# A change to a kernel

A Trainium2 kernel in raw Bass for eight cores. Each change is traced through the code before it is run; then its result is given, and at the end why.

## The inputs

From the reference program:

~~~python
D_MODEL = 2048
BATCH = 4
SEQ = 2048
DEPTH = 1
DEC_BATCH = 128
DEC_SEQ = 8
PAST_LEN = 16384
PAGE_SIZE = 128
MIX_WIDTH = D_MODEL
GLA_WIDTH = MIX_WIDTH // 2
GMLP_WIDTH = MIX_WIDTH - GLA_WIDTH
GLA_HEADS = 4
GLA_DV = GLA_WIDTH // GLA_HEADS
GLA_DK = GLA_DV // 2
GLA_KEY_WIDTH = GLA_HEADS * GLA_DK
GLA_GATE_RANK = 16
GLA_TAU = 16.0
GLA_CHUNK = 64
GMLP_GROUPS = 8
GMLP_GROUP_DIM = GMLP_WIDTH // GMLP_GROUPS
GMLP_CHUNK = 128
D_FF = -(-8 * D_MODEL // (3 * 256)) * 256
PLE_DIM = 256
EPS = 1e-6
IN_SIZES = (GLA_KEY_WIDTH, GLA_KEY_WIDTH, GLA_WIDTH, GLA_WIDTH, GLA_GATE_RANK, GMLP_WIDTH, GMLP_WIDTH)
IN_WIDTH = sum(IN_SIZES)
kernel_name = 'hybrid_gla_gmlp_step'
def setup_inputs(seed: int = 0) -> dict:
    key = jax.random.key(seed)
    ks = jax.random.split(key, 26)
    def nrm(k, shape, scale):
        return jax.random.normal(k, shape, jnp.float32) * scale
    def gain(k, shape):
        return 1.0 + nrm(k, shape, 0.02)
    return {
        'x_prompt': nrm(ks[0], (BATCH, SEQ, D_MODEL), 1.0),
        'x_sample': nrm(ks[1], (DEC_BATCH, DEC_SEQ, D_MODEL), 1.0),
        'state_gla': nrm(ks[2], (DEPTH, DEC_BATCH, GLA_HEADS, GLA_DK, GLA_DV), 0.3),
        'p_prompt': nrm(ks[3], (DEPTH, BATCH, SEQ, PLE_DIM), 1.0),
        'p_sample': nrm(ks[4], (DEPTH, DEC_BATCH, DEC_SEQ, PLE_DIM), 1.0),
        'g_mix': gain(ks[5], (DEPTH, D_MODEL)),
        'w_in': nrm(ks[6], (DEPTH, D_MODEL, IN_WIDTH), D_MODEL ** -0.5),
        'w_a2': nrm(ks[7], (DEPTH, GLA_GATE_RANK, GLA_KEY_WIDTH), GLA_GATE_RANK ** -0.5),
        'b_a': nrm(ks[8], (DEPTH, GLA_KEY_WIDTH), 0.1),
        'g_gla_norm': gain(ks[9], (DEPTH, GLA_HEADS, GLA_DV)),
        'g_gmlp_ln': gain(ks[10], (DEPTH, GMLP_WIDTH)),
        'b_gmlp_ln': nrm(ks[11], (DEPTH, GMLP_WIDTH), 0.02),
        'w_s': nrm(ks[12], (DEPTH, GMLP_GROUPS, GMLP_CHUNK, GMLP_CHUNK), 0.5 * GMLP_CHUNK ** -0.5),
        'b_s': 1.0 + nrm(ks[13], (DEPTH, GMLP_GROUPS, GMLP_CHUNK), 0.1),
        'g_gmlp_out': gain(ks[14], (DEPTH, GMLP_WIDTH)),
        'w_out': nrm(ks[15], (DEPTH, MIX_WIDTH, D_MODEL), MIX_WIDTH ** -0.5),
        'g_ffn': gain(ks[16], (DEPTH, D_MODEL)),
        'w_ffn_in': nrm(ks[17], (DEPTH, D_MODEL, 2 * D_FF), D_MODEL ** -0.5),
        'w_ffn_out': nrm(ks[18], (DEPTH, D_FF, D_MODEL), D_FF ** -0.5),
        'w_ple': nrm(ks[19], (DEPTH, PLE_DIM, D_MODEL), PLE_DIM ** -0.5),
        'g_ple': gain(ks[20], (DEPTH, D_MODEL)),
        'g_ple_gate': gain(ks[21], (DEPTH, D_MODEL)),
        'w_ple_gate': nrm(ks[22], (DEPTH, D_MODEL, D_MODEL), D_MODEL ** -0.5),
        'g_final': gain(ks[23], (D_MODEL,)),
    }
~~~

## The kernel

This version passes the check below. Parts that the changes do not touch are left out, as marked.

~~~python
import numpy as np
import concourse.bass as bass
import concourse.mybir as mybir
from concourse.bass_utils import run_bass_kernel_spmd
from contextlib import ExitStack
F32 = mybir.dt.float32
BF16 = mybir.dt.bfloat16
AF = mybir.ActivationFunctionType
ALU = mybir.AluOpType
AX = mybir.AxisListType
D = 2048
NT = 9
# ... lines 13 to 23 left out
class Signal:
    def __init__(self, nc, es, name, counts, counted):
        self.name = name
        self.sem = es.enter_context(nc.semaphore(name))
# ... lines 28 to 31 left out
    def mark(self, *key, by=1, drains=None):
        assert key not in self.now, (self.name, key)
        self.n += by
        self.now[key] = self.n
        if drains is not None:
            self.drained[drains] = (self.name, self.n)
        return self.sem
    def at(self, *key):
        return self.counted[key] if self.counted is not None else 1
# ... lines 41 to 44 left out
    def wait_ge(self, sig, value):
        if self.passed.get(sig.name, 0) < value:
            self.eng.wait_ge(sig.sem, value)
            self.passed[sig.name] = value
class Psum:
# ... lines 50 to 55 left out
    def take(self, b, key):
        before, self.held[b] = self.held[b], key
        self.of[key] = b
        return before
    def mark(self, *key):
        return self.filled[self.of[key]].mark(*key)
    def bank(self, *key):
        return self.counted["bank"][key] if self.counted else 0
class Space:
    pass
def memory(nc):
    m = Space()
    arena = nc.alloc_sbuf_tensor("arena", [128, 207 * KB // 4], F32)
    def at(kb, shape, dt):
        n = 1
        for s in shape[1:]:
            n *= s
        off = int(kb * KB)
        assert off % 4 == 0 and off == kb * KB
        words = (n * (2 if dt == BF16 else 4) + 3) // 4
        assert off // 4 + words <= 207 * KB // 4
        ap = arena[0:shape[0], off // 4:off // 4 + words]
        if dt == BF16:
            ap = ap.bitcast(BF16)
        ap = ap[:, 0:n]
        if len(shape) == 3:
            ap = ap.rearrange("p (a b) -> p a b", a=shape[1])
        elif len(shape) == 4:
            ap = ap.rearrange("p (a b c) -> p a b c", a=shape[1], b=shape[2])
        return ap
# ... lines 86 to 89 left out
    m.walow4 = at(137.3125, [128, 16, 128], BF16)
    m.wa2b = at(141.3125, [128, 128], F32)
# ... lines 92 to 102 left out
    m.pcol = at(149.8125, [128, 8], F32)
    m.identf = at(68, [128, 128], F32)
    m.grow = at(68.5, [128, 512], F32)
    m.onerow = at(70.5, [128, 128], F32)
    m.walow = at(0, [128, 16, 16], F32)
    m.gmix = at(149.84375, [128, D], F32)
    m.x = [at(k, [128, D], F32) for k in (157.84375, 165.84375, 120, 128, 88, 96, 104, 112)]
    m.ss = [at(173.84375 + i / 32, [128, 2], F32) for i in range(4)]
    m.xnP = at(0, [128, 8, D], BF16)
    m.kdtok = [at(173.96875, [128, 4, 512], BF16), at(32, [128, 4, 512], BF16)]
    m.UT = at(177.96875, [128, 4, 512], BF16)
    m.kdT = [at(183.5, [128, 512], BF16), at(182.5, [128, 512], BF16)]
    m.apT = at(36, [128, 8, 16, 128], BF16)
    m.aT = at(36, [128, NT, 16, 128], BF16)
    m.alow = at(205, [128, 512], F32)
    m.la = at(197, [128, 4, 512], F32)
# ... lines 119 to 169 left out
    m.ps = [at(137.25, [128, 6], F32), at(137.28125, [128, 6], F32)]
# ... lines 171 to 183 left out
    m.Wc = [s.rearrange("p (c k n) -> p c k n", c=4, k=16) for s in slot]
# ... lines 185 to 192 left out
    return 0 if t == 8 else (t + 1) % 3
def ple_bank(t, db):
    return (0, 1, 2, 3, 6, 7)[(4 * t + db) % 6]
PREV_SLOT = {"p1": 0, "p0": 4}
# ... lines 197 to 204 stand in the diff
    ("at", 8): 0, "o": (1, 2), "kv": (5, 0), "v": (4, 3), ("r", 8): (1, 2),
}
def pe_program(nc, m, s, ps):
    pe = Stream(nc.tensor)
# ... lines 209 to 215 left out
    def take(b, *key):
        before = ps.take(b, key)
        if before is not None and ps.counted:
            sig, value = ps.counted["drained"][before]
            pe.wait_ge(s.named[sig], value)
        return ps.ap[b]
    def dense(o, lhs, rhs, nk):
        for k in range(nk):
            mm = nc.tensor.matmul(o, lhsT=lhs(k), rhs=rhs(k), start=k == 0, stop=k == nk - 1)
        return mm
    def transposes(dst, srcs):
        for j, src in enumerate(srcs):
            mm = nc.tensor.transpose(out=dst[:, j * 128:(j + 1) * 128], in_=src, identity=m.ident)
        return mm
    def tb(b):
        return ps.ap[b][:].bitcast(BF16)
    def gain_rows():
        pe.wait_ge(s.dve_init, s.dve_init.at("onerow"))
        pe.wait_ge(s.ld_grow, s.ld_grow.at())
        for c in range(4):
            bank = take(BANK["gm"][c], "gm", c)
            nc.tensor.matmul(bank[:], lhsT=m.onerow[32 * c:32 * c + 1, :], rhs=m.grow[32 * c:32 * c + 1, :], start=True,
                             stop=True).then_inc(ps.mark("gm", c), 1)
    def x_tr(kind, t, *halves):
        xn = m.xnP[:, t, :] if kind == "p" else m.aT[:, t, :, :].rearrange("p k j -> p (k j)")
        for hf in halves:
            b = tr()
            take(b, "xt", kind, t, hf)
            pe.wait_ge(s.dve_init, s.dve_init.at("ident"))
# ... lines 245 to 253 stand in the diff
                pe.wait_ge(s.dve_xt, s.dve_xt.at("m", t, 1))
    def rows(g, k):
        if g in PREV_SLOT:
            return m.apT[:, PREV_SLOT[g]:PREV_SLOT[g] + 4, k, :]
# ... lines 258 to 263 stand in the diff
        normed(g)
        dense(by_tile(bank, g), lambda k: m.walow4[:, k, :], lambda k: rows(g, k), 16).then_inc(ps.mark("al", g), 1)
    def decay(g):
        n = 128 * len(TILES[g])
        src = m.alowS if g == "s" else m.alow
        pe.wait_ge(s.ld_wa2b, s.ld_wa2b.at())
        for c in range(4):
            bank = take(BANK["la", g][c], "la", g, c)
            pe.wait_ge(s.act_dec, s.act_dec.at("alow", g))
            nc.tensor.matmul(bank[:, 0:n], lhsT=m.wa2b[32 * c:32 * c + 17, :], rhs=src[32 * c:32 * c + 17, 0:n], start=True,
                             stop=True).then_inc(ps.mark("la", g, c), 1)
    def keys(g, *cs):
        for c in cs:
            bank = take(BANK["k", g][c], "k", g, c)
            pe.wait_ge(s.ld_wk[c], s.ld_wk[c].at())
            normed(g)
            dense(by_tile(bank, g), lambda k: m.Wc[0][:, c, k, :], lambda k: rows(g, k), 16).then_inc(ps.mark("k", g, c), 1)
    def queries(g, *cs):
        for c in cs:
            bank = take(BANK["q", g][c], "q", g, c)
            pe.wait_ge(s.ld_wq[c], s.ld_wq[c].at())
            normed(g)
            dense(by_tile(bank, g), lambda k: m.Wc[3][:, c, k, :], lambda k: rows(g, k), 16).then_inc(ps.mark("q", g, c), 1)
    def kd_tr(g, pair):
        b = tr()
        take(b, "kdt", g, pair)
        for i in range(2):
            pe.wait_ge(s.dve_kd, s.dve_kd.at(g, 2 * pair + i))
            for t in range(4):
                mm = nc.tensor.transpose(out=tb(b)[:, (2 * t + i) * 128:(2 * t + i + 1) * 128],
                                         in_=m.kdT[i][:, t * 128:(t + 1) * 128], identity=m.ident)
        mm.then_inc(ps.mark("kdt", g, pair), 1)
# ... lines 296 to 303 left out
    def state_s(*ds):
        for d in ds:
# ... lines 306 to 312 left out
            for h in range(4):
                pe.wait_ge(s.ld_w[1 + h // 2], s.ld_w[1 + h // 2].at("v", h // 2))
                mm = nc.tensor.matmul(ps.ap[BANK["S"][h // 2]][:, (h % 2) * 256:(h % 2 + 1) * 256],
# ... lines 316 to 318 left out
                if d == 15 and h % 2 == 1:
                    mm.then_inc(ps.mark("S", h // 2), 1)
            if d < 15:
                mm.then_inc(s.pe_used.mark("UT", d), 1)
    def tok_proj(t, slot, name, half):
        where = BANK.get((name, t), BANK.get(name))
        bank = take(where[half] if where else nxt(), name, t, half)
        pe.wait_ge(s.ld_w[slot], s.ld_w[slot].at(name, half))
        pe.wait_ge(s.act_xt, s.act_xt.at("m", t, 0))
# ... lines 328 to 335 left out
    def attention(t):
        g = "s" if t == 8 else "m%d" % (t // 4)
        kx, qx, c0 = (m.kTs, m.qTs, 0) if t == 8 else (m.kT, m.qT, 128 * t)
        bank = take(BANK["at", 8] if t == 8 else nxt(), "at", t)
        for h in range(4):
            pe.wait_ge(s.dve_kq, s.dve_kq.at("k", g, h))
            pe.wait_ge(s.dve_kq, s.dve_kq.at("q", g, h))
            mm = nc.tensor.matmul(bank[:, h * 128:(h + 1) * 128], lhsT=kx[:, h, c0:c0 + 128], rhs=qx[:, h, c0:c0 + 128],
                                  start=True, stop=True)
        mm.then_inc(ps.mark("at", t), 1)
# ... lines 346 to 358 left out
    def sample_q(*seqs):
        for i in seqs:
# ... lines 361 to 365 left out
            for h in range(4):
                mm = nc.tensor.matmul(ps.ap[BANK["o"][h // 2]][:, (h % 2) * 256:(h % 2 + 1) * 256], lhsT=m.qTm[i % 2][:, h, :],
                                      rhs=m.s0b[i % 2][:, h, :], start=i == 0 and h % 2 == 0, stop=False)
            mm.then_inc(s.pe_used.mark("qs", i), 1)
    def sample_kv(*seqs):
        for i in seqs:
# ... lines 372 to 374 left out
            for h in range(4):
                if h % 2 == 0:
                    bank = take(BANK["kv"][h // 2], "kv", i, h // 2)
                mm = nc.tensor.matmul(bank[:, (h % 2) * 256:(h % 2 + 1) * 256], lhsT=m.ktm[i % 2][:, h * 128:(h + 1) * 128],
                                      rhs=m.vtoks[:, h * 256:(h + 1) * 256], start=True, stop=True)
                if h % 2 == 1:
                    mm.then_inc(ps.mark("kv", i, h // 2), 1)
    def sample_o():
        pe.wait_ge(s.dve_smp, s.dve_smp.at("attbs"))
        for h in range(4):
            mm = nc.tensor.matmul(ps.ap[BANK["o"][h // 2]][:, (h % 2) * 256:(h % 2 + 1) * 256], lhsT=m.attbs[:, h, :],
                                  rhs=m.vtoks[:, h * 256:(h + 1) * 256], start=False, stop=h % 2 == 1)
            if h % 2 == 1:
                mm.then_inc(ps.mark("o", 8, h // 2), 1)
    def output(t):
        pe.wait_ge(s.dve_st, s.dve_st.at("Sb", t))
        pe.wait_ge(s.dve_gla, s.dve_gla.at("attb", t))
        for h in range(4):
# ... lines 393 to 397 left out
            mm = nc.tensor.matmul(reg, lhsT=m.attb[t % 2][:, h, :], rhs=m.vtok[:, t, h * 256:(h + 1) * 256], start=False,
                                  stop=True)
            if h % 2 == 1:
                mm.then_inc(ps.mark("o", t, h // 2), 1)
    def state(t):
        pe.wait_ge(s.act_kq, s.act_kq.at(t // 2 * 2))
        for h in range(4):
# ... lines 405 to 407 left out
            mm = nc.tensor.matmul(bank[:, (h % 2) * 256:(h % 2 + 1) * 256], lhsT=m.ktok[:, t, h * 128:(h + 1) * 128],
                                  rhs=m.vtok[:, t, h * 256:(h + 1) * 256], start=True, stop=True)
            if h % 2 == 1:
                mm.then_inc(ps.mark("st", t, h // 2), 1)
# ... lines 412 to 417 left out
    def mixing(t):
# ... lines 419 to 425 left out
        for g in range(8):
            if g % 4 == 0:
                bank = take(nxt(), "mx", t, g // 4)
            mm = nc.tensor.matmul(bank[:, (g % 4) * 128:(g % 4 + 1) * 128], lhsT=w[:, g, :],
                                  rhs=m.vn[t % 2][:, g * 128:(g + 1) * 128], start=True, stop=True)
            if g % 4 == 3:
                mm.then_inc(ps.mark("mx", t, g // 4), 1)
# ... lines 433 to 437 left out
    def o_proj(t, *dbs):
        for db in dbs:
            slot = (1, 2, 0, 3)[db]
            bank = take(nxt(), "op", t, db)
            pe.wait_ge(s.ld_w[slot], s.ld_w[slot].at("o", db))
# ... lines 443 to 446 left out
    def f_tr(t):
        for hf in range(2):
# ... lines 449 to 451 left out
            transposes(tb(b), [m.xf[t % 2][:, (hf * 8 + j) * 128:(hf * 8 + j + 1) * 128] for j in range(8)]).then_inc(
# ... lines 453 to 471 left out
    def ffn_out(fb, t, *dbs):
        slot = (0, 3)[fb % 2]
        for db in dbs:
            bank = take(nxt(), "f2", fb, t, db)
            pe.wait_ge(s.ld_w[slot], s.ld_w[slot].at("f2", fb))
# ... lines 477 to 480 left out
    def g_tr(t, hf):
# ... lines 482 to 484 left out
        transposes(tb(b), [m.xg[t % 2][:, (hf * 8 + j) * 128:(hf * 8 + j + 1) * 128] for j in range(8)]).then_inc(
            ps.mark("gt", t, hf), 1)
    def gate(t, *dbs):
        for db in dbs:
            turn.append(0)
            bank = take(4 + len(turn) % 2, "ga", t, db)
# ... lines 491 to 493 left out
            else:
                pe.wait_ge(s.ld_w[1 + db], s.ld_w[1 + db].at("pg", db))
# ... lines 496 to 505 left out
    def embed(t, *dbs):
        for db in dbs:
            bank = take(ple_bank(t, db), "pe", t, db)
            pe.wait_ge(s.ld_wple, s.ld_wple.at())
            pe.wait_ge(s.ld_pT[t % 2], s.ld_pT[t % 2].at(t))
# ... lines 511 to 534 stand in the diff
    state_u(0, 1, 2, 3, 4, 5, 6, 7)
    x_tr("m", 8, 1)
    x_tr("m", 0, 0, 1)
    state_s(0, 1, 2, 3, 4)
# ... lines 539 to 546 left out
    x_tr("m", 1, 0, 1)
    alow("s")
    x_tr("m", 2, 0, 1)
    decay("s")
    x_tr("m", 3, 0, 1)
    keys("s", 0, 1, 2, 3)
    alow("m0")
    x_tr("m", 4, 0, 1)
# ... lines 555 to 707 left out
    embed(7, 1, 2, 3)
    gate(6, 2)
    gate(7, 0, 1, 3)
# ... lines 711 to 717 stand in the diff
        act.wait_ge(ps.filled[b], ps.filled[b].at(*key))
        return ps.ap[b]
    def used(sig, *key):
        act.wait_ge(sig, sig.at(*key))
    def gain_rows():
        for c in range(4):
            src = bank("gm", c)
            nc.scalar.copy(out=m.gmix[:, c * 512:(c + 1) * 512], in_=src[:]).then_inc(
                s.act_gm.mark(c, drains=("gm", c)), 1)
    def square(kind, n):
        t = (PREV if kind == "p" else MAIN)[n]
        i = n if kind == "p" else XB[n]
        ss = m.ss[n % 4]
        xn = m.xnP[:, t, :] if kind == "p" else m.aT[:, t, :, :].rearrange("p k j -> p (k j)")
        act.wait_ge(s.ld_x[i], s.ld_x[i].at(kind, n))
        if kind == "p" and t == 0:
            act.wait_ge(s.pool_init, s.pool_init.at("walow4"))
        if n >= 4 or kind == "m":
            k2, n2 = (kind, n - 4) if n >= 4 else ("p", n + 4)
            act.wait_ge(s.dve_norm, s.dve_norm.at("xn", k2, (PREV if k2 == "p" else MAIN)[n2]))
        if kind == "m":
            if t == 8:
                act.wait_ge(s.dve_init, s.dve_init.at("ident"))
                act.wait_ge(s.dve_init, s.dve_init.at("onec"))
            else:
                bank("k", "p1" if t < 4 else "p0", 3)
                bank("al", "p1" if t < 4 else "p0")
        nc.scalar.activation(out=xn, in_=m.x[i], func=AF.Square, scale=float(D) ** -0.5, accum_out=ss[:, 0:1]).then_inc(
            s.act_norm.mark("sq", kind, n), 1)
    def root(kind, n):
        ss = m.ss[n % 4]
        act.wait_ge(s.act_norm, s.act_norm.at("sq", kind, n))
        nc.scalar.activation(out=ss[:, 1:2], in_=ss[:, 0:1], func=AF.Ln, bias=EPS).then_inc(
            s.act_norm.mark("ln", kind, n), 1)
        act.wait_ge(s.act_norm, s.act_norm.at("ln", kind, n))
        nc.scalar.activation(out=ss[:, 1:2], in_=ss[:, 1:2], func=AF.Exp, scale=-0.5).then_inc(
            s.act_norm.mark("rs", kind, n), 1)
    def stats(kind, *ns):
        for n in ns:
            square(kind, n)
            root(kind, n)
    def alow(g):
        n = 128 * len(TILES[g])
        if g in ("p0", "m0", "m1"):
            bank("la", {"p0": "p1", "m0": "p0", "m1": "m0"}[g], 3)
        src = bank("al", g)
        act.wait_ge(s.dve_init, s.dve_init.at("onec"))
        nc.scalar.activation(out=(m.alowS if g == "s" else m.alow)[:, 0:n], in_=src[:, 0:n], func=AF.Identity,
                             bias=m.onec).then_inc(s.act_dec.mark("alow", g, drains=("al", g)), 1)
    def log_a(g, c):
        n = 128 * len(TILES[g])
        la = m.laS if g == "s" else m.la
# ... lines 770 to 785 stand in the diff
                                 bias=bias[:, c:c + 1]).then_inc(s.act_dec.mark("ek", g, c), 1)
    def e_keys(g):
        act.wait_ge(s.dve_dec, s.dve_dec.at("lam", g, 3))
        for c in range(4):
            if g == "m0":
                act.wait_ge(s.dve_kd, s.dve_kd.at("p0", c))
            else:
                act.wait_ge(s.dve_kq, s.dve_kq.at("k", "m0", c))
        nc.scalar.activation(out=m.ek, in_=m.la, func=AF.Exp, scale=1.0 / 16).then_inc(s.act_dec.mark("ek", g), 1)
    def e_queries(g):
# ... lines 796 to 799 left out
        nc.scalar.activation(out=m.eq, in_=m.la, func=AF.Exp, scale=-1.0 / 16).then_inc(s.act_dec.mark("eq", g), 1)
    def e_sample():
        for c in range(4):
            act.wait_ge(s.dve_dec, s.dve_dec.at("scan", "s", c))
        nc.scalar.activation(out=m.ekS, in_=m.laS, func=AF.Exp, scale=1.0 / 16).then_inc(s.act_dec.mark("ek", "s"), 1)
        nc.scalar.activation(out=m.eqS, in_=m.laS, func=AF.Exp, scale=-1.0 / 16).then_inc(s.act_dec.mark("eq", "s"), 1)
        nc.scalar.activation(out=m.dsm, in_=m.laS.rearrange("p c (i j) -> p c i j", j=8)[:, :, :, 7], func=AF.Exp,
                             scale=-1.0 / 16).then_inc(s.act_dec.mark("dsm"), 1)
    def kd_copy(g, pair):
        src = bank("kdt", g, pair)[:].bitcast(BF16)
        nc.scalar.copy(out=m.kdtok[0 if g == "p0" else 1][:, :, pair * 256:(pair + 1) * 256],
                       in_=src.rearrange("p (t j) -> p t j", t=4)).then_inc(s.act_kd.mark(g, pair, drains=("kdt", g, pair)), 1)
    def ut_copy(d):
        src = bank("U", d)
# ... lines 814 to 819 stand in the diff
            nc.scalar.copy(out=m.aT[:, t, 0:8, :], in_=src.rearrange("p (k t) -> p k t", k=8)).then_inc(
                s.act_xt.mark("m", t, 0, drains=("xt", "m", t, 0)), 1)
    def v_copy(t, *halves):
        dst = m.vtoks if t == 8 else m.vtok[:, t, :]
        for half in halves:
# ... lines 825 to 829 left out
            nc.scalar.copy(out=dst[:, half * 512:(half + 1) * 512], in_=src[:]).then_inc(
                s.act_v.mark(t, half, drains=("v", t, half)), 1)
    def s0b(*seqs):
        for i in seqs:
            if i == 0:
                bank("la", "s", 3)
                used(s.act_dec, "dsm")
# ... lines 837 to 843 left out
            nc.scalar.copy(out=m.s0b[i % 2], in_=m.s0f[i % 4]).then_inc(s.act_smp.mark("s0b", i), 1)
    def kte_copy():
        src = bank("kte")[:].bitcast(BF16)
        nc.scalar.copy(out=m.ktoks, in_=src[:, 0:512]).then_inc(s.act_smp.mark("ktoks", drains=("kte",)), 1)
    def ktm(*seqs):
        for i in seqs:
            if i < 2:
# ... lines 851 to 853 left out
                act.wait_ge(s.pool_init, s.pool_init.at("ET"))
# ... lines 855 to 858 left out
    def ktok_copy(t0):
        src = bank("ktok", t0)[:].bitcast(BF16)
        nc.scalar.copy(out=m.ktok[:, t0:t0 + 2, :], in_=src.rearrange("p (u j) -> p u j", u=2)).then_inc(
            s.act_kq.mark(t0, drains=("ktok", t0)), 1)
    def first_decay():
        act.wait_ge(s.dve_dec, s.dve_dec.at("cm", "m0"))
        nc.scalar.activation(out=m.G0, in_=m.cm[:, :, 0:1], func=AF.Exp, scale=-1.0 / 16).then_inc(s.act_dec.mark("G0"), 1)
    def tile_decay():
        act.wait_ge(s.dve_dec, s.dve_dec.at("Fd"))
        nc.scalar.activation(out=m.Fd, in_=m.Fd, func=AF.Exp, scale=-1.0 / 16).then_inc(s.act_dec.mark("Fd"), 1)
    def silu_r(t, half):
        src = bank("r", t, half)
# ... lines 871 to 878 left out
    def head_norms(t):
# ... lines 880 to 896 left out
        nc.scalar.activation(out=oss[:, 4:8], in_=oss[:, 0:4], func=AF.Sqrt, bias=EPS, scale=1.0).then_inc(
# ... lines 898 to 932 left out
    def sample_vn():
        act.wait_ge(s.dve_sp, s.dve_sp.at("vs"))
        bank("mx", 6, 1)
        nc.scalar.copy(out=m.vn[0], in_=m.gv[8]).then_inc(s.act_sp.mark("vn", 8), 1)
    def mix_norm(t):
# ... lines 938 to 946 left out
        nc.scalar.activation(out=m.ms[i][:, 1:2], in_=m.ms[i][:, 0:1], func=AF.Sqrt, bias=EPS, scale=1.0).then_inc(
            s.act_sp.mark("rt", t), 1)
    def cat_m(t):
        src = bank("mnt", t)[:].bitcast(BF16)
        nc.scalar.copy(out=m.catM[:, t, :, :], in_=src.rearrange("p (k j) -> p k j", k=8)).then_inc(
            s.act_sp.mark("catM", t, drains=("mnt", t)), 1)
    def f_norm(t):
# ... lines 954 to 961 left out
        nc.scalar.activation(out=m.sf[i][:, 1:2], in_=m.sf[i][:, 0:1], func=AF.Sqrt, bias=EPS, scale=1.0).then_inc(
            s.act_f.mark("rt", t), 1)
    def f_copy(t):
        src = bank("ft", t, 0)[:].bitcast(BF16)
        bank("op", t, 3)
        nc.scalar.copy(out=m.catO[:, t, :, :], in_=src.rearrange("p (k j) -> p k j", k=8)).then_inc(
# ... lines 968 to 971 left out
        src = bank("f1", u, c, gi, 0)
# ... lines 973 to 984 left out
    def g_root(t):
        act.wait_ge(s.dve_g, s.dve_g.at("sum", t))
        nc.scalar.activation(out=m.fs[:, t, 5:6], in_=m.fs[:, t, 4:5], func=AF.Sqrt, bias=EPS, scale=1.0).then_inc(
            s.act_g.mark("rt", t), 1)
    def g_copy(t):
        src = bank("gt", t, 0)[:].bitcast(BF16)
        bank("f1", 2 * NFB - 1, 1, 2, 1)
        nc.scalar.copy(out=m.catO[:, slot_of(t), :, :], in_=src.rearrange("p (k j) -> p k j", k=8)).then_inc(
# ... lines 993 to 999 left out
        src = bank("ga", t, db)
# ... lines 1001 to 1015 left out
    def p_root(t):
        act.wait_ge(s.dve_tail, s.dve_tail.at("psum", t))
        nc.scalar.activation(out=m.ps[t % 2][:, 5:6], in_=m.ps[t % 2][:, 4:5], func=AF.Sqrt, bias=EPS, scale=1.0).then_inc(
# ... lines 1019 to 1025 left out
    def h_root(t):
        act.wait_ge(s.dve_tail, s.dve_tail.at("hsum", t))
        nc.scalar.activation(out=m.fs[:, t, 5:6], in_=m.fs[:, t, 4:5], func=AF.Sqrt, bias=EPS, scale=1.0).then_inc(
            s.act_tail.mark("hrt", t), 1)
    def early_root():
        act.wait_ge(s.dve_tail, s.dve_tail.at("pe", 8, 3))
        nc.scalar.activation(out=m.ps[0][:, 4:5], in_=m.ps[0][:, 4:5], func=AF.Sqrt, bias=EPS, scale=1.0).then_inc(
            s.act_tail.mark("table"), 1)
    def last_scale(db):
        hs = m.h[8][:, db * 512:(db + 1) * 512]
        act.wait_ge(s.dve_tail, s.dve_tail.at("rs", 8))
        act.wait_ge(s.pool_tail, s.pool_tail.at(db))
        nc.scalar.activation(out=hs, in_=hs, func=AF.Copy, scale=m.fs[:, 8, 5:6]).then_inc(s.act_tail.mark("y", db), 1)
# ... lines 1039 to 1088 stand in the diff
    for c in range(4):
        log_a("m0", c)
    log_b("m0")
    s0b(0)
# ... lines 1093 to 1104 left out
    alow("m1")
    s0b(2)
    ktm(2)
    for c in range(4):
        log_a("m1", c)
    log_b("m1")
# ... lines 1111 to 1292 left out
def dve_program(nc, m, s, ps):
    dve = Stream(nc.vector)
    def bank(*key):
        b = ps.bank(*key)
        dve.wait_ge(ps.filled[b], ps.filled[b].at(*key))
        return ps.ap[b]
    def used(sig, *key):
        dve.wait_ge(sig, sig.at(*key))
    def fill(ap, value, key):
        nc.vector.memset(ap, value).then_inc(s.dve_init.mark(key), 1)
    def norm(kind, *ns):
        for n in ns:
            t = (PREV if kind == "p" else MAIN)[n]
            i = n if kind == "p" else XB[n]
            xn = m.xnP[:, t, :] if kind == "p" else m.aT[:, t, :, :].rearrange("p k j -> p (k j)")
            for c in range(4):
                dve.wait_ge(s.act_gm, s.act_gm.at(c))
            dve.wait_ge(s.act_norm, s.act_norm.at("rs", kind, n))
            nc.vector.scalar_tensor_tensor(out=xn, in0=m.x[i], scalar=m.ss[n % 4][:, 1:2], in1=m.gmix, op0=ALU.mult,
# ... lines 1312 to 1318 stand in the diff
                                          s.dve_xt.mark("p", t, hf, drains=("xt", "p", t, hf)), 1)
    def xt_main(*ts):
        for t in ts:
            src = bank("xt", "m", t, 1)[:].bitcast(BF16)
            nc.vector.tensor_copy(out=m.aT[:, t, 8:16, :], in_=src.rearrange("p (k t) -> p k t", k=8)).then_inc(
                s.dve_xt.mark("m", t, 1, drains=("xt", "m", t, 1)), 1)
    def scan(g, *cs):
        n = 128 * len(TILES[g])
# ... lines 1327 to 1333 stand in the diff
    def suffix(g):
        for c in range(4):
            dve.wait_ge(s.dve_dec, s.dve_dec.at("scan", g, c))
        if g == "p1":
            nc.vector.tensor_scalar(out=m.pcol[:, 0:4], in0=m.la[:, :, 511], scalar1=-1.0 / 16, scalar2=None,
                                    op0=ALU.mult).then_inc(s.dve_dec.mark("pcol", g), 1)
        else:
            dve.wait_ge(s.dve_dec, s.dve_dec.at("pcol", "p1"))
            nc.vector.scalar_tensor_tensor(out=m.pcol[:, 4:8], in0=m.la[:, :, 511], scalar=-1.0 / 16, in1=m.pcol[:, 0:4],
                                           op0=ALU.mult, op1=ALU.add).then_inc(s.dve_dec.mark("pcol", g), 1)
    def decayed_keys(g, *cs):
        for c in cs:
            src = bank("k", g, c)
            if c >= 2:
                bank("kdt", g, 0)
            elif g == "p0":
                bank("kdt", "p1", 1)
            dve.wait_ge(s.act_dec, s.act_dec.at("ek", g, c))
            nc.vector.tensor_tensor(out=m.kdT[c % 2], in0=src[:], in1=m.ek[:, c, :], op=ALU.mult).then_inc(
                s.dve_kd.mark(g, c, drains=("k", g, c)), 1)
    def ut_copy(d):
        src = bank("U", d)
        if d >= 4:
            dve.wait_ge(s.pe_used, s.pe_used.at("UT", d - 4))
        nc.vector.tensor_copy(out=m.UT[:, d % 4, :], in_=src[:]).then_inc(s.dve_ut.mark(d, drains=("U", d)), 1)
# ... lines 1359 to 1363 left out
    def decay_columns(g):
        k = 4 * (g == "m1")
        la4 = m.la.rearrange("p c (t j) -> p c t j", j=128)
        for c in range(4):
            dve.wait_ge(s.dve_dec, s.dve_dec.at("scan", g, c))
# ... lines 1369 to 1383 left out
    def start_state():
        for hp in range(2):
            dve.wait_ge(s.dve_st, s.dve_st.at("S", hp))
        dve.wait_ge(s.act_dec, s.act_dec.at("G0"))
# ... lines 1388 to 1391 left out
    def keys(g, *cs):
        n = 128 * len(TILES[g])
        ek = m.ekS if g == "s" else m.ek
        for c in cs:
            dst = m.kTs[:, c, :] if g == "s" else m.kT[:, c, 512 * (g == "m1"):512 * (g == "m1") + 512]
            src = bank("k", g, c)
            if g == "s":
                bank("U", 15)
            dve.wait_ge(s.act_dec, s.act_dec.at("ek", g))
            nc.vector.tensor_tensor(out=dst, in0=src[:, 0:n], in1=ek[:, c, 0:n], op=ALU.mult).then_inc(
                s.dve_kq.mark("k", g, c, drains=("k", g, c)), 1)
    def queries(g, *cs):
        n = 128 * len(TILES[g])
        eq = m.eqS if g == "s" else m.eq
        for c in cs:
            dst = m.qTs[:, c, :] if g == "s" else m.qT[:, c, 512 * (g == "m1"):512 * (g == "m1") + 512]
            src = bank("q", g, c)
            dve.wait_ge(s.act_dec, s.act_dec.at("eq", g))
# ... lines 1410 to 1415 left out
    def end_keys():
        for c in range(4):
            dve.wait_ge(s.dve_kq, s.dve_kq.at("k", "s", c))
        dve.wait_ge(s.act_dec, s.act_dec.at("dsm"))
# ... lines 1420 to 1435 left out
        src = bank("at", t)
# ... lines 1437 to 1494 left out
    def next_state(t):
# ... lines 1496 to 1504 left out
        if t < 7:
            dve.wait_ge(s.dve_st, s.dve_st.at("Tt", t, 1))
            dve.wait_ge(s.act_dec, s.act_dec.at("Fd"))
# ... lines 1508 to 1597 left out
        src = bank("ft", t, 1)[:].bitcast(BF16)
# ... lines 1599 to 1605 left out
        src = bank("f1", u, c, gi, 1)
# ... lines 1607 to 1646 left out
        src = bank("gt", t, 1)[:].bitcast(BF16)
# ... lines 1648 to 1650 left out
    def p_sum(t):
        for db in range(4):
            dve.wait_ge(s.act_tail, s.act_tail.at("psq", t, db))
        ss = m.ps[t % 2]
        nc.vector.reduce_sum(out=ss[:, 4:5], in_=ss[:, 0:4], axis=AX.X).then_inc(s.dve_tail.mark("psum", t), 1)
    def p_norm(t, *dbs):
        ss = m.ps[t % 2]
        if dbs[0] == 0:
            dve.wait_ge(s.act_tail, s.act_tail.at("prt", t))
            nc.vector.reciprocal(out=ss[:, 5:6], in_=ss[:, 5:6]).then_inc(s.dve_tail.mark("prs", t), 1)
# ... lines 1661 to 1709 left out
    fill(m.walow4, 0.0, "walow4 0")
# ... lines 1711 to 1713 left out
    used(s.pool_init, "identf")
# ... lines 1715 to 1720 left out
    fill(m.m8.rearrange("p (t j) -> p t j", t=16)[:, :, 0:1], 0.0, "m8 0")
    fill(m.m128, 1.0, "m128 1")
    used(s.dve_init, "m128 1")
    fill(m.m128.rearrange("p (t j) -> p t j", t=4)[:, :, 0:1], 0.0, "m128 0")
# ... lines 1725 to 1772 stand in the diff
    sample_q(0, 1)
    xt_main(5)
    scan("m0", 0, 1)
    xt_main(6)
    scan("m0", 2, 3)
    xt_main(7)
# ... lines 1779 to 1783 left out
    keys("m0", 0, 1)
    sample_q(3)
    sample_state(1)
    scan("m1", 0)
    keys("m0", 2)
    scan("m1", 1)
    sample_q(4)
    sample_state(2)
    scan("m1", 2)
    keys("m0", 3)
    scan("m1", 3)
# ... lines 1795 to 1981 left out
def pool_program(nc, m, d, s, ps):
# ... lines 1983 to 1986 left out
    def select(ap, pattern, base, cm, key, op=ALU.is_ge, value=0.0):
        nc.gpsimd.affine_select(out=ap, in_=ap, pattern=pattern, compare_op=op, fill=value, base=base,
                                channel_multiplier=cm).then_inc(s.pool_init.mark(key), 1)
# ... lines 1990 to 1992 left out
    def gate_rows():
        pool.wait_ge(s.dve_init, s.dve_init.at("walow4 0"))
        pool.wait_ge(s.ld_walow, s.ld_walow.at())
        for c in range(4):
            cp = nc.gpsimd.tensor_copy(out=m.walow4[:, :, 32 * c:32 * c + 16], in_=m.walow)
        cp.then_inc(s.pool_init.mark("walow4"), 1)
    def masks():
        pool.wait_ge(s.dve_init, s.dve_init.at("ET 1"))
        select(m.ET, [[-8, 16]], 0, 1, "ET a")
        pool.wait_ge(s.pool_init, s.pool_init.at("ET a"))
# ... lines 2003 to 2006 left out
        pool.wait_ge(s.pool_init, s.pool_init.at("blk a"))
        select(blk, [[-8, 16], [0, 8]], 0, 1, "blk b")
        pool.wait_ge(s.pool_init, s.pool_init.at("blk b"))
# ... lines 2010 to 2012 left out
    def load_keys(c, n):
        pool.wait_ge(s.ld_x[n], s.ld_x[n].at("p", n))
        nc.gpsimd.dma_start(out=m.Wc[0][:, c, :, :], in_=d.w_k[c]).then_inc(s.ld_wk[c].mark(by=16), 16)
    def load_queries(c):
        pool.wait_ge(s.dve_norm, s.dve_norm.at("xn", "m", MAIN[5 + c // 2]))
        nc.gpsimd.dma_start(out=m.Wc[3][:, c, :, :], in_=d.w_q[c]).then_inc(s.ld_wq[c].mark(by=16), 16)
    def load(slot, src, *key):
        nc.gpsimd.dma_start(out=m.W[slot].rearrange("p (q k) n -> p q (k n)", q=4),
                            in_=src.rearrange("q p n -> p q n")).then_inc(s.ld_w[slot].mark(*key, by=16), 16)
# ... lines 2022 to 2040 left out
    def load_f1(u):
        for v in range(2):
# ... lines 2043 to 2046 left out
            nc.gpsimd.dma_start(out=m.Wh[1 + u % 2][:, v, :, :].rearrange("p (q k) n -> p q (k n)", q=2),
                                in_=d.w_f1[u, v].rearrange("q p n -> p q n")).then_inc(s.ld_f1[u % 2][v].mark(u, by=16), 16)
# ... lines 2049 to 2056 left out
    def load_p(t):
# ... lines 2058 to 2061 left out
        nc.gpsimd.dma_start(out=m.pT[t % 2], in_=d.pmT[t]).then_inc(s.ld_pT[t % 2].mark(t, by=16), 16)
# ... lines 2063 to 2075 left out
    def load_ple():
        filled("f2", NFB - 2, 8, 3)
        nc.gpsimd.dma_start(out=m.wple, in_=d.w_ple.rearrange("a p n -> p a n")).then_inc(s.ld_wple.mark(by=16), 16)
    def sample_decay(*seqs):
        for i in seqs:
            pool.wait_ge(s.act_smp, s.act_smp.at("s0b", i))
            pool.wait_ge(s.act_dec, s.act_dec.at("dsm"))
# ... lines 2083 to 2085 left out
    def decay_state(t):
        pool.wait_ge(s.dve_st, s.dve_st.at("Tt", t, 1))
        pool.wait_ge(s.act_dec, s.act_dec.at("Fd"))
# ... lines 2089 to 2098 left out
        pool.wait_ge(s.ld_gfin, s.ld_gfin.at())
        nc.gpsimd.tensor_tensor(out=hs, in0=hs, in1=m.gfin[:, db * 512:(db + 1) * 512], op=ALU.mult).then_inc(
            s.pool_tail.mark(db), 1)
# ... lines 2102 to 2111 stand in the diff
        load_queries(c)
    sample_decay(0, 1, 2, 3, 4, 5, 6, 7, 8, 9)
    load_r(0)
    sample_decay(10, 11)
# ... lines 2116 to 2153 left out
def sp_program(nc, m, d, s, ps):
# ... lines 2155 to 2158 left out
    def used(sig, *key):
        sp.wait_ge(sig, sig.at(*key))
    def load(out, src, sem):
        nc.sync.dma_start(out=out, in_=src).then_inc(sem, 16)
    def x_prev(n):
        t = PREV[n]
        load(m.x[n], d.xp[t * 128:(t + 1) * 128, :], s.ld_x[n].mark("p", n, by=16))
    def x_main(n):
        i, t = XB[n], MAIN[n]
        if n < 4:
            used(s.dve_norm, "xn", "p", PREV[n])
        else:
            used(s.dve_norm, "xn", "m", MAIN[(0, 2, 3, 1, 4)[n - 4]])
        load(m.x[i], d.xm[t * 128:(t + 1) * 128, :], s.ld_x[i].mark("m", n, by=16))
# ... lines 2173 to 2182 left out
        load(out, vec.partition_broadcast(128), sig.mark(by=16))
    def residual(t):
# ... lines 2185 to 2197 left out
        load(m.h[t], d.xm[t * 128:(t + 1) * 128, :], s.ld_h[t].mark(by=16))
    def turn(t, hf):
# ... lines 2200 to 2205 left out
        nc.sync.dma_start(out=(m.catO, m.catM)[hf][:, sl, :, :], in_=m.xg[t % 2][:, hf * 1024:(hf + 1) * 1024],
                          transpose=True).then_inc(s.ld_gT[sl].mark(*((t,) if hf else (t, "half")), by=16), 16)
    def turn_on(t):
# ... lines 2209 to 2213 left out
        nc.sync.dma_start(out=m.catO[:, t, :, :], in_=m.on[i], transpose=True).then_inc(s.ld_on[i].mark(t, by=16), 16)
    def y_half(t, q):
        used(s.dve_tail, "y", t, q)
        load(d.y[t * 128:(t + 1) * 128, q * 1024:(q + 1) * 1024], m.h[t][:, q * 1024:(q + 1) * 1024],
             s.st_y[t].mark(q, by=16))
    def y_last(db):
# ... lines 2220 to 2232 stand in the diff
    for i in range(15):
        state_out(i)
        if 1 <= i < 13:
            state_in(i + 3)
        if i == 6:
            used(s.act_dec, "eq", "m1")
            filled("la", "m1", 3)
# ... lines 2240 to 2243 left out
    load(m.wsb, d.w_sT, s.ld_ws.mark(by=16))
# ... lines 2245 to 2251 left out
    load(d.spo, m.Sf, s.st_spo.mark(by=16))
    used(s.act_gla, "sq", 7, 3)
    load(m.ws8, d.w_sTs, s.ld_wsm.mark("ws8", by=16))
    load(m.bT, d.b_sT, s.ld_wsm.mark(by=16))
# ... lines 2256 to 2262 left out
    load(d.vso, m.gv[8], s.st_vso.mark(by=16))
# ... lines 2264 to 2300 left out
def build_nc():
    counts, counted = {}, None
    for final in (False, True):
# ... lines 2304 to 2313 left out
        d.g_mix = din("g_mix", [D])
# ... lines 2315 to 2317 left out
        d.w_al = din("w_al", [128, 16, 16])
        d.w_a2b = din("w_a2b", [128, 128])
# ... lines 2320 to 2339 left out
        with ExitStack() as es:
# ... lines 2341 to 2404 left out
            s.ld_h = [sig("ld_h%d" % t) for t in range(NT)]
# ... lines 2406 to 2414 left out
            s.st_spo = sig("st_spo")
            s.st_vso = sig("st_vso")
            s.st_y = [sig("st_y%d" % t) for t in range(8)]
# ... lines 2418 to 2424 stand in the diff
        counted = counts
    return nc
_NC_CACHE = {}
def kernel(x_prompt, x_sample, state_gla, p_prompt, p_sample, g_mix, w_in, w_a2, b_a, g_gla_norm, g_gmlp_ln, b_gmlp_ln,
# ... lines 2429 to 2436 left out
    wa2b = np.zeros((128, 128), np.float32)
    for c in range(4):
        wa2b[32 * c:32 * c + 16] = f(w_a2).reshape(16, 512)[:, c * 128:(c + 1) * 128]
        wa2b[32 * c + 16] = f(b_a).reshape(512)[c * 128:(c + 1) * 128]
    wf1 = f(w_ffn_in).reshape(2, 8, 128, 2, 2 * NFB, 256)
    shared = {
        "g_mix": f(g_mix).reshape(D), "w_q": blocks(win[:, 0:512], 128), "w_k": blocks(win[:, 512:1024], 128),
        "w_tok": quart(np.concatenate([win[:, 1024:3072], win[:, 3088:5136]], axis=1)),
        "w_al": np.ascontiguousarray(win[:, 3072:3088].reshape(16, 128, 16).transpose(1, 0, 2)),
# ... lines 2446 to 2459 left out
        ps = p_sample[0, 16 * c:16 * c + 16].reshape(128, 256)
# ... lines 2461 to 2475 left out
    ss = np.zeros((1, 128, 4, 128, 256), np.float32)
# ... lines 2477 to 2487 left out
~~~

## The check

Each version is built for the chip and then run in the instruction-level simulator with its race detector on. The run must end, and the outputs must be finite and agree with the reference within bounds. A version can fail by a data race, a semaphore race, a deadlock, NaN or inf, wrong values, a read of memory that it has not written, or a refusal by the build. The simulator fills memory that was never written with NaN and refuses most reads of bytes that still belong to an earlier tile.

## Change 1, to the kernel above

~~~diff
--- before.py
+++ after.py
@@ -197,8 +197,8 @@
 TILES = {"p1": (4, 5, 6, 7), "p0": (0, 1, 2, 3), "s": (8,), "m0": (0, 1, 2, 3), "m1": (4, 5, 6, 7)}
 BANK = {
     "gm": (0, 1, 2, 3), "S": (4, 5), "U": (0, 1, 2, 3),
-    ("al", "p1"): 4, ("la", "p1"): (5, 0, 1, 2), ("k", "p1"): (3, 4, 5, 0),
-    ("al", "p0"): 1, ("la", "p0"): (2, 3, 4, 5), ("k", "p0"): (0, 1, 2, 3),
+    ("al", "p1"): 4, ("la", "p1"): (0, 1, 2, 4), ("k", "p1"): (3, 5, 0, 2),
+    ("al", "p0"): 4, ("la", "p0"): (4, 6, 7, 4), ("k", "p0"): (1, 3, 5, 0),
     ("al", "s"): 0, ("la", "s"): (1, 2, 3, 0), ("k", "s"): (4, 5, 1, 2), ("q", "s"): (0, 4, 0, 4), ("v", 8): (3, 5),
     ("al", "m0"): 3, ("la", "m0"): (3, 5, 1, 2), ("k", "m0"): (4, 3, 4, 3), ("q", "m0"): (4, 3, 4, 3),
     ("al", "m1"): 3, ("la", "m1"): (5, 0, 4, 3), ("k", "m1"): (4, 3, 4, 3), ("q", "m1"): (4, 3, 4, 3),
@@ -245,9 +245,11 @@
             pe.wait_ge(s.dve_norm, s.dve_norm.at("xn", kind, t))
             transposes(tb(b), [xn[:, (hf * 8 + j) * 128:(hf * 8 + j + 1) * 128] for j in range(8)]).then_inc(
                 ps.mark("xt", kind, t, hf), 1)
-    def normed(g):
-        for t in TILES[g]:
+    def normed(g, *ts):
+        for t in ts or TILES[g]:
             if g in ("p1", "p0"):
+                if t in (2, 3):
+                    pe.wait_ge(s.act_xt, s.act_xt.at("p", t, 0))
                 pe.wait_ge(s.dve_xt, s.dve_xt.at("p", t, 1))
             else:
                 pe.wait_ge(s.act_xt, s.act_xt.at("m", t, 0))
@@ -258,6 +260,28 @@
         return m.aT[:, TILES[g][0]:TILES[g][-1] + 1, k, :]
     def by_tile(bank, g):
         return bank[:, 0:128 * len(TILES[g])].rearrange("p (t j) -> p t j", j=128)
+    def pieces(o, lhs, g, ts):
+        for t in ts:
+            i = t - TILES[g][0]
+            normed(g, t)
+            for k in range(16):
+                mm = nc.tensor.matmul(o[:, 128 * i:128 * i + 128], lhsT=lhs(k), rhs=m.apT[:, PREV_SLOT[g] + i, k, :],
+                                      start=k == 0, stop=k == 15)
+        return mm
+    def alow_of(g, *ts):
+        if ts[0] == TILES[g][0]:
+            take(BANK["al", g], "al", g)
+            pe.wait_ge(s.pool_init, s.pool_init.at("walow4"))
+        mm = pieces(ps.ap[BANK["al", g]], lambda k: m.walow4[:, k, :], g, ts)
+        if ts[-1] == TILES[g][-1]:
+            mm.then_inc(ps.mark("al", g), 1)
+    def keys_of(g, c, *ts):
+        if ts[0] == TILES[g][0]:
+            take(BANK["k", g][c], "k", g, c)
+            pe.wait_ge(s.ld_wk[c], s.ld_wk[c].at())
+        mm = pieces(ps.ap[BANK["k", g][c]], lambda k: m.Wc[0][:, c, k, :], g, ts)
+        if ts[-1] == TILES[g][-1]:
+            mm.then_inc(ps.mark("k", g, c), 1)
     def alow(g):
         bank = take(BANK["al", g], "al", g)
         pe.wait_ge(s.pool_init, s.pool_init.at("walow4"))
@@ -511,24 +535,37 @@
             dense(bank[:], lambda k: m.pT[t % 2][:, k, :], lambda k: m.wple[:, k, db * 512:(db + 1) * 512], 2).then_inc(
                 ps.mark("pe", t, db), 1)
     gain_rows()
-    for t in (4, 5, 6, 7):
-        x_tr("p", t, 0, 1)
-    alow("p1")
+    x_tr("p", 4, 0, 1)
+    x_tr("p", 5, 0, 1)
+    alow_of("p1", 4)
+    x_tr("p", 6, 0, 1)
+    alow_of("p1", 5)
+    x_tr("p", 7, 0, 1)
+    alow_of("p1", 6)
+    keys_of("p1", 0, 4, 5, 6)
+    alow_of("p1", 7)
+    keys_of("p1", 0, 7)
     x_tr("p", 0, 0, 1)
-    keys("p1", 0)
-    x_tr("p", 1, 0, 1)
     decay("p1")
     keys("p1", 1)
+    alow_of("p0", 0)
+    keys_of("p0", 0, 0)
+    x_tr("p", 1, 0, 1)
+    alow_of("p0", 1)
+    keys_of("p0", 0, 1)
+    keys("p1", 2)
     x_tr("p", 2, 0, 1)
-    keys("p1", 2)
+    alow_of("p0", 2)
+    keys_of("p0", 0, 2)
+    kd_tr("p1", 0)
     x_tr("p", 3, 0, 1)
+    alow_of("p0", 3)
     keys("p1", 3)
-    alow("p0")
-    kd_tr("p1", 0)
+    keys_of("p0", 0, 3)
     decay("p0")
-    keys("p0", 0)
+    keys("p0", 1)
     kd_tr("p1", 1)
-    keys("p0", 1, 2, 3)
+    keys("p0", 2, 3)
     kd_tr("p0", 0)
     x_tr("m", 8, 0)
     kd_tr("p0", 1)
@@ -711,7 +748,7 @@
     embed(8, 0, 1, 2, 3)
     gate(7, 2)
     gate(8, 0, 1, 3, 2)
-def act_program(nc, m, s, ps):
+def act_program(nc, m, d, s, ps):
     act = Stream(nc.scalar)
     def bank(*key):
         b = ps.bank(*key)
@@ -770,16 +807,22 @@
         src = bank("la", g, c)
         nc.scalar.activation(out=la[:, c, 0:n], in_=src[:, 0:n], func=AF.Exp, scale=-1.0).then_inc(
             s.act_dec.mark("e", g, c, drains=("la", g, c)), 1)
+    def log(g, *cs):
+        for c in cs:
+            log_a(g, c)
+            act.wait_ge(s.act_dec, s.act_dec.at("e", g, c))
+            nc.scalar.activation(out=m.la[:, c, :], in_=m.la[:, c, :], func=AF.Ln, bias=1.0).then_inc(
+                s.act_dec.mark("la", g, c), 1)
     def log_b(g):
         n = 128 * len(TILES[g])
         la = m.laS if g == "s" else m.la
         act.wait_ge(s.act_dec, s.act_dec.at("e", g, 3))
         nc.scalar.activation(out=la[:, :, 0:n], in_=la[:, :, 0:n], func=AF.Ln, bias=1.0).then_inc(
             s.act_dec.mark("la", g), 1)
-    def ek_prev(g):
+    def ek_prev(g, *cs):
         bias = m.pcol[:, 0:4] if g == "p1" else m.pcol[:, 4:8]
         act.wait_ge(s.dve_dec, s.dve_dec.at("pcol", g))
-        for c in range(4):
+        for c in cs:
             if g == "p0":
                 act.wait_ge(s.dve_kd, s.dve_kd.at("p1", c))
             nc.scalar.activation(out=m.ek[:, c, :], in_=m.la[:, c, :], func=AF.Exp, scale=1.0 / 16,
@@ -814,6 +857,10 @@
         if d >= 4:
             act.wait_ge(s.pe_used, s.pe_used.at("UT", d - 4))
         nc.scalar.copy(out=m.UT[:, d % 4, :], in_=src[:]).then_inc(s.act_ut.mark(d, drains=("U", d)), 1)
+    def xt_prev(t):
+        src = bank("xt", "p", t, 0)[:].bitcast(BF16)
+        nc.scalar.copy(out=m.apT[:, (t + 4) % 8, 0:8, :], in_=src.rearrange("p (k t) -> p k t", k=8)).then_inc(
+            s.act_xt.mark("p", t, 0, drains=("xt", "p", t, 0)), 1)
     def xt_copy(*ts):
         for t in ts:
             src = bank("xt", "m", t, 0)[:].bitcast(BF16)
@@ -1039,50 +1086,56 @@
         act.wait_ge(s.act_tail, s.act_tail.at("y", db))
         nc.scalar.dma_start(out=m.y[8 * 128:9 * 128, db * 512:(db + 1) * 512], in_=hs).then_inc(
             s.st_yl[db].mark(8, db, by=16), 16)
+    nc.scalar.dma_start(out=m.grow[0:128:32, :], in_=d.g_mix.rearrange("(c n) -> c n", c=4)).then_inc(s.ld_grow.mark(by=16), 16)
+    nc.scalar.dma_start(out=m.walow, in_=d.w_al).then_inc(s.ld_walow.mark(by=16), 16)
+    nc.scalar.dma_start(out=m.wa2b, in_=d.w_a2b).then_inc(s.ld_wa2b.mark(by=16), 16)
     act.wait_ge(s.dve_init, s.dve_init.at("pcol"))
     nc.scalar.activation(out=m.pcol[:, 0:1], in_=m.pcol[:, 0:1], func=AF.Exp).then_inc(s.act_gm.mark("table"), 1)
     gain_rows()
-    stats("p", 0, 1, 2, 3, 4, 5)
+    stats("p", 0, 1, 2, 3, 4)
     alow("p1")
-    stats("p", 6, 7)
-    for c in range(4):
-        log_a("p1", c)
-    log_b("p1")
+    log("p1", 0, 1)
+    stats("p", 5)
+    log("p1", 2, 3)
+    stats("p", 6)
+    ek_prev("p1", 0, 1)
+    stats("p", 7)
+    xt_prev(2)
+    ek_prev("p1", 2, 3)
+    kd_copy("p1", 0)
+    xt_prev(3)
+    alow("p0")
+    log("p0", 0, 1, 2, 3)
+    kd_copy("p1", 1)
     stats("m", 0)
-    square("m", 1)
-    ek_prev("p1")
-    alow("p0")
-    kd_copy("p1", 0)
-    for c in range(4):
-        log_a("p0", c)
-    log_b("p0")
-    root("m", 1)
-    stats("m", 2, 3)
-    ek_prev("p0")
-    kd_copy("p1", 1)
+    ek_prev("p0", 0, 1, 2, 3)
     kd_copy("p0", 0)
     kd_copy("p0", 1)
     xt_copy(8)
+    stats("m", 1)
     ut_copy(0)
     ut_copy(2)
-    stats("m", 4, 5)
     xt_copy(0)
     ut_copy(4)
     ut_copy(6)
+    stats("m", 2)
+    ut_copy(8)
+    stats("m", 3)
+    ut_copy(10)
+    stats("m", 4)
+    ut_copy(12)
+    stats("m", 5)
+    ut_copy(14)
     stats("m", 6)
-    ut_copy(8)
-    ut_copy(10)
-    stats("m", 7)
-    ut_copy(12)
-    ut_copy(14)
-    stats("m", 8)
     xt_copy(1)
     alow("s")
+    stats("m", 7)
     xt_copy(2)
     for c in range(4):
         log_a("s", c)
     log_b("s")
     xt_copy(3)
+    stats("m", 8)
     e_sample()
     alow("m0")
     xt_copy(4)
@@ -1312,7 +1365,7 @@
                                            op1=ALU.mult).then_inc(s.dve_norm.mark("xn", kind, t), 1)
     def xt_prev(*ts):
         for t in ts:
-            for hf in range(2):
+            for hf in ((1,) if t in (2, 3) else (0, 1)):
                 src = bank("xt", "p", t, hf)[:].bitcast(BF16)
                 nc.vector.tensor_copy(out=m.apT[:, (t + 4) % 8, hf * 8:(hf + 1) * 8, :],
                                       in_=src.rearrange("p (k t) -> p k t", k=8)).then_inc(
@@ -1327,7 +1380,10 @@
         la = m.laS if g == "s" else m.la
         mask = {"s": m.m8, "m0": m.m128, "m1": m.m128}.get(g, m.eq[:, 0, :])
         for c in cs:
-            dve.wait_ge(s.act_dec, s.act_dec.at("la", g))
+            if g in ("p1", "p0"):
+                dve.wait_ge(s.act_dec, s.act_dec.at("la", g, c))
+            else:
+                dve.wait_ge(s.act_dec, s.act_dec.at("la", g))
             dve.wait_ge(s.dve_init, s.dve_init.at({"s": "m8 0", "m0": "m128 0", "m1": "m128 0"}.get(g, "ones")))
             nc.vector.tensor_tensor_scan(out=la[:, c, 0:n], data0=mask[:, 0:n], data1=la[:, c, 0:n], initial=0.0,
                                          op0=ALU.mult, op1=ALU.add).then_inc(s.dve_dec.mark("scan", g, c), 1)
@@ -1725,48 +1781,52 @@
     fill(m.cm[:, :, 8:10], 0.0, "cm end")
     norm("p", 0, 1)
     xt_prev(4)
+    xt_prev(5)
     norm("p", 2)
-    xt_prev(5)
+    xt_prev(6)
     norm("p", 3)
-    xt_prev(6)
     xt_prev(7)
-    norm("p", 4, 5)
+    norm("p", 4)
+    scan("p1", 0, 1)
+    norm("p", 5)
     xt_prev(0)
+    scan("p1", 2, 3)
+    suffix("p1")
+    xt_prev(1)
     norm("p", 6)
-    xt_prev(1)
+    decayed_keys("p1", 0, 1)
     norm("p", 7)
     xt_prev(2)
-    scan("p1", 0)
     xt_prev(3)
-    scan("p1", 1, 2, 3)
-    suffix("p1")
+    decayed_keys("p1", 2, 3)
     norm("m", 0)
-    decayed_keys("p1", 0, 1, 2, 3)
     scan("p0", 0, 1, 2, 3)
     suffix("p0")
-    norm("m", 1, 2)
     decayed_keys("p0", 0, 1, 2, 3)
+    norm("m", 1)
+    ut_copy(1)
+    xt_main(8)
+    ut_copy(3)
+    ut_copy(5)
+    xt_main(0)
+    ut_copy(7)
+    norm("m", 2)
+    ut_copy(9)
     norm("m", 3)
-    ut_copy(1)
+    ut_copy(11)
     norm("m", 4)
-    ut_copy(3)
-    xt_main(8)
+    ut_copy(13)
     norm("m", 5)
-    ut_copy(5)
-    ut_copy(7)
-    xt_main(0)
+    ut_copy(15)
     norm("m", 6)
-    ut_copy(9)
-    ut_copy(11)
-    norm("m", 7)
-    ut_copy(13)
-    ut_copy(15)
-    norm("m", 8)
     clear_q()
     first_state()
-    xt_main(1, 2, 3)
+    xt_main(1, 2)
+    norm("m", 7)
+    xt_main(3)
     scan("s", 0, 1, 2, 3)
     keys("s", 0, 1, 2, 3)
+    norm("m", 8)
     xt_main(4)
     queries("s", 0, 1, 2, 3)
     end_keys()
@@ -2102,10 +2162,10 @@
     identity()
     gate_rows()
     masks()
-    load_keys(0, 1)
-    load_keys(1, 3)
-    load_keys(2, 5)
-    load_keys(3, 6)
+    load_keys(0, 0)
+    load_keys(1, 2)
+    load_keys(2, 4)
+    load_keys(3, 5)
     load_v(0)
     load_v(1)
     for c in range(4):
@@ -2220,13 +2280,12 @@
         used(s.dve_tail, "yl", db)
         load(d.y[8 * 128:9 * 128, db * 512:(db + 1) * 512], m.h[8][:, db * 512:(db + 1) * 512],
              s.st_yl[db].mark(8, db, by=16))
-    load(m.grow[0:128:32, :], d.g_mix.rearrange("(c n) -> c n", c=4), s.ld_grow.mark(by=16))
-    load(m.walow, d.w_al, s.ld_walow.mark(by=16))
-    for n in range(7):
+    for n in range(8):
         x_prev(n)
-    load(m.wa2b, d.w_a2b, s.ld_wa2b.mark(by=16))
-    x_prev(7)
-    for n in range(NT):
+    x_main(0)
+    x_main(1)
+    used(s.ld_w[2], "v", 1)
+    for n in range(2, NT):
         x_main(n)
     for i in range(4):
         state_in(i)
@@ -2418,7 +2477,7 @@
             s.st_yl = [sig("st_yl%d" % db) for db in range(4)]
             s.named = named
             pe_program(nc, m, s, ps)
-            act_program(nc, m, s, ps)
+            act_program(nc, m, d, s, ps)
             dve_program(nc, m, s, ps)
             pool_program(nc, m, d, s, ps)
             sp_program(nc, m, d, s, ps)
~~~

### Trace

1. The hunks in order.
 - `BANK`: new banks for `la` and `k` of p1 and p0 and for `al` of p0; la p0 now uses 6 and 7.
 - `normed`: takes optional tiles, and waits on `act_xt` ("p", t, 0) for t = 2, 3.
 - `pieces`, `alow_of`, `keys_of`: matmul groups of one tile each, 128 columns of a bank.
 - PE order: the p1/p0 prologue is interleaved by tile.
 - `act_program` takes `d`.
 - `log` does Exp then Ln per c; `ek_prev` takes the c values; `scan` waits on ("la", g, c) for p1/p0.
 - ACT `xt_prev(t)` copies half 0 of tiles 2 and 3; DVE `xt_prev` keeps only half 1 for those.
 - ACT issues the loads of `grow`, `walow`, `wa2b`, and its program is reordered.
 - DVE is reordered, including `ut_copy`, `xt_main` and `norm("m", ...)`.
 - Pool: `load_keys` is gated on ld_x 0, 2, 4, 5.
 - SP: x_prev 0 to 7, x_main 0 and 1, a wait on `ld_w[2]`, then the rest.
 - `build_nc` passes `d`.

2. Banks. `take` waits for the drain of the previous key. al p1 takes 4; la p1 takes 0, 1, 2 after gm and 4 after al p1; k p1 takes 3, 5, 0, 2, where 0 and 2 wait for la p1 0 and la p1 2. al p0 takes 4 after la p1 3. k p0 0 takes 1 after la p1 1. la p0 takes 4 (after al p0), 6, 7, then 4 again after la p0 0, which `log("p0", 0, ...)` drains first. k p0 1, 2, 3 take 3, 5, 0 after k p1 0, 1, 2. Each drain is printed in `alow`, `log_a` or `decayed_keys`, so the reuse is ordered.

3. Do the piecewise groups break accumulation? The Trainium skill's PSUM page says `first_mm` clears bits over the whole bank, not data. In `pieces` tile t runs k = 0..15 before tile t+1 starts in that bank. Tile 5's `start` clears tile 4's bits, but tile 4's columns 0:128 already hold a finished sum. al in bank 4 and k in bank 3 are different banks. The increment sits on the last tile's last matmul. Closed.

4. apT halves. ACT writes slot (t+4)%8, so tile 2 goes to slot 6 and tile 3 to slot 7, k 0..7; DVE writes k 8..15. `pieces` reads `PREV_SLOT["p0"] + 2 = 6`. `normed` waits on both. Only tiles 2 and 3 mark `act_xt` for "p", matching `if t in (2, 3)`. Closed.

5. First prologue trips for a cycle. DVE runs `norm("p", 4)`, then `scan("p1", 0, 1)`, before `xt_prev(0)`. The scan needs ACT's `log("p1", 0, 1)`, which needs PE `decay("p1")`, which follows `x_tr("p", 0, 0, 1)`. That transpose needs norm p 4 (already run, with tile 0 being n = 4) and the transposed banks of tile 7, drained by `xt_prev(7)` earlier. ACT's `alow("p1")` follows stats 0 to 4 and needs alow_of tile 7, also fed. No cycle.

6. Middle of the prologue. ACT `xt_prev(2)` needs x_tr p 2; on PE that follows `keys("p1", 2)`, whose bank 0 was drained by log p1 0. ACT `kd_copy("p1", 0)` needs dve_kd p1 0 and 1, which DVE reaches after `norm("p", 6)`, with `ek_prev("p1", 0, 1)` issued before stats 7. ACT `xt_prev(3)` follows; PE's x_tr p 3 follows kd_tr p1 0. `decayed_keys("p1", 2, 3)` waits for kdt p1 0, k p1 2 and 3, and the second `ek_prev`. k p1 3 follows `alow_of("p0", 3)`, which needs DVE `xt_prev(3)` (earlier on DVE) and ACT `xt_prev(3)`. ACT reaches it after kd_copy p1 0. No cycle here.

7. la reuse. `log("p0", ...)` overwrites `m.la` after ACT's `ek_prev("p1", ...)` read it; DVE's scans and suffix come before ("pcol", "p1"), on which ACT has waited. `ek_prev("p0")` waits on dve_kd p1 c before overwriting ek. Closed.

8. Loads from ACT. `m.grow`, `m.walow`, `m.wa2b` have the same destinations and semaphore marks of 16; readers wait on `ld_grow`, `ld_walow`, `ld_wa2b`. The DMA page names ACT as an HWDGE issuer. Tile 0's `square` still waits for pool_init "walow4" before xnP overwrites `walow`. Closed.

9. SP's `used(s.ld_w[2], "v", 1)` names the key that `state_s` uses with h//2 = 1. The body of `load_v` is left out, so what it waits on is not decided here.

10. State phase. PE after the hunk's last line `kd_tr("p0", 1)` runs, in this order:
 `state_u(0, 1, 2, 3, 4, 5, 6, 7)`
 `x_tr("m", 8, 1)`
 `x_tr("m", 0, 0, 1)`
 `state_s(0, 1, 2, 3, 4)`.
 `"U": (0, 1, 2, 3)` gives four banks for eight keys. So U 0..3 fill them, and U 4..7 each require one earlier U key to be drained: four drains in all before PE can pass `state_u(7)`. The body of `state_u` is left out, but the four-entry table and `take`'s `drained` wait fix this count.

11. Who drains U? Even d: ACT, `ut_copy(0)`, `ut_copy(2)`, `xt_copy(0)`, `ut_copy(4)`. Odd d: DVE, whose new order is
 `ut_copy(1)`
 `xt_main(8)`
 `ut_copy(3)`.
 Question: can `xt_main(8)` run before U 3 is drained? It does `src = bank("xt", "m", t, 1)`, which waits for the mark of ("xt", "m", 8, 1). That mark is set only by `x_tr("m", 8, 1)`; the earlier `x_tr("m", 8, 0)` marks half 0 only. PE reaches half 1 only after `state_u(7)`.

12. Counting the drains possible while DVE stands at `xt_main(8)`: U 1 on DVE, U 0 and U 2 on ACT. ACT then stands at `xt_copy(0)`, which needs ("xt", "m", 0, 0), also issued after `state_u`. Three drains allow seven U keys; the eighth needs U 3, whose only drain is DVE's `ut_copy(3)`, queued behind `xt_main(8)`. PE waits for DVE, DVE waits for PE. VectorE and ScalarE queues are strict FIFO per the TensorE page, so nothing can step over.

13. Could another line free it? In the removed DVE order `ut_copy(3)` stood before `xt_main(8)`, giving drains 0, 1, 2, 3. The new order `ut_copy(3)`, `ut_copy(5)`, `xt_main(0)` after `xt_main(8)` offers no second path. `Signal.mark` asserts each key once, so neither U 3 nor xt m 8 1 has another producer.

14. Of the remaining places, briefly: main square waits `bank("k", "p1" or "p0", 3)` still name the last k of each group, since PE issues c = 3 last. These waits close.

15. Weighing: the prologue's banks, halves and loads close. The cycle in steps 10 to 13 holds on every schedule: PE at U 7 for bank of U 3, DVE at `xt_main(8)`, ACT at `xt_copy(0)`. All outputs depend on work behind it. The forecast is a deadlock.

Verdict before the run: it deadlocks (chance of passing: 3 in 100).

### Result

The version deadlocked.

~~~text
DeadlockException: Deadlock detected!
simulate(): machine quiescent with 5 timeline(s) still parked — deadlock:
  Core 0: DVE waits for PE, PE waits for DVE.
  Core 0: DVE is stuck at I-13125 (EventSemaphore, just before kernel.py:1376): filled7 (Sem107) is 11 and must be >= 12. PE I-700 (Matmult, kernel.py:228) would add 1, but comes 17 instructions after I-683, where PE is stuck; 32 more instructions would add to it.
  Core 0: PE is stuck at I-683 (EventSemaphore, just before kernel.py:224): dve_ut (Sem130) is 1 and must be >= 2. DVE I-13128 (TensorCopy, kernel.py:1414) would add 1, but comes 3 instructions after I-13125, where DVE is stuck; 6 more instructions would add to it.
  Core 0: ACT is stuck at I-11540 (EventSemaphore, just before kernel.py:867): filled6 (Sem106) is 12 and must be >= 13. PE I-709 (Matmult, kernel.py:228) would add 1, but comes 26 instructions after I-683, where PE is stuck; 31 more instructions would add to it.
  Core 0: PL is stuck at I-16020 (EventSemaphore, just before kernel.py:2078): dve_norm (Sem126) is 10 and must be >= 14. DVE I-13138 (TensorScalarPtr, kernel.py:1364) would add 1, but comes 13 instructions after I-13125, where DVE is stuck; 6 more instructions would add to it.
  Core 0: SP is stuck at I-16274 (EventSemaphore, just before kernel.py:2222): dve_norm (Sem126) is 10 and must be >= 11. DVE I-13138 (TensorScalarPtr, kernel.py:1364) would add 1, but comes 13 instructions after I-13125, where DVE is stuck; 6 more instructions would add to it.
~~~

## Why change 1 failed

Another version passed the same check. Against the failing version (the hunks that bear on the fault; one other is left out):

~~~diff
--- before.py
+++ after.py
@@ -1805,11 +1805,11 @@
     decayed_keys("p0", 0, 1, 2, 3)
     norm("m", 1)
     ut_copy(1)
+    ut_copy(3)
     xt_main(8)
-    ut_copy(3)
     ut_copy(5)
+    ut_copy(7)
     xt_main(0)
-    ut_copy(7)
     norm("m", 2)
     ut_copy(9)
     norm("m", 3)
~~~

DVE's new order is `ut_copy(1)`, `xt_main(8)`, `ut_copy(3)`. `xt_main(8)` waits for ("xt", "m", 8, 1), which PE marks in `x_tr("m", 8, 1)`, issued after `state_u(0, 1, 2, 3, 4, 5, 6, 7)`. `"U": (0, 1, 2, 3)` gives four banks, so `take` lets U 7 through only once U 3 is drained, and `ut_copy(3)` is that drain.

The numbers fit: `dve_ut` is 1 (U 1) and PE needs 2, given by TensorCopy I-13128, three instructions behind I-13125, where DVE waits for `filled7` to reach 12. PE's I-700, 17 instructions behind I-683, would supply it. ACT likely stands at `xt_copy(0)`. SP's 11 and Pool's 14 on `dve_norm` (now 10: eight p, two m) fit `norm("m", 2)` and `norm("m", 5)`, so both only follow.

In the passing kernel the same `xt_main(8)` was protected by `ut_copy(3)` before it. The repair puts it back, which cures the cycle. `ut_copy(7)` before `xt_main(0)` lies in the same hunk; PE's printed order does not need it. The rule, a bank's drain must not queue behind a wait on PE work that follows PE's next take of that bank, comes from the code. A chip would hang too: the Trainium skill's hang page names unsatisfiable semaphore waits as a cause. Not run.

The trace in hindsight. The forecast was right. Steps 10 to 13 decided it, and their count holds: U 0, U 1 and U 2 drain, U 3 does not, so seven keys pass and U 7 waits. They assumed the left-out `state_u` follows the bank table; the message confirms it.

Step 2 is false in "Each drain is printed in `alow`, `log_a` or `decayed_keys`": the gm drains stand in `gain_rows`, and the earlier keys of banks 6 and 7 went unchecked.

Step 9's doubt is settled: SP is stuck on `dve_norm`, which fits `x_main(5)`, past the `ld_w[2]` wait. Step 5 took tile 0 as n = 4 from the left-out `PREV`.

To carry over. When copies that drain PSUM banks are reordered on an in-order engine, count the banks of each rotating key and check that no copy waiting for later PE work stands ahead of a drain that PE needs to get there.
